# Modulated gated convolution with stick-breaking, latent and memory attention

A Trainium2 kernel in raw Bass, and a series of changes to it. Each change is traced through the code, then its result is given.

Five engine programs run in one Block and are ordered only by counting semaphores, with long loops turned into `Fori`. Weight chunks pass from sync into `WST`; scalar rounds them into `WH`, gpsimd subtracts the remainder into `WL`, and the tensor engine projects into `PS`. Attention does the same per head: `hi_head` and `lo_head` split queries, keys and values into float32r pairs, the tensor engine forms scores, and scalar writes a sigmoid or an exponential into one of the four `SC` slots. For the 16 `sbk` heads the vector engine scans each sigmoid row from the last key to the first against `ACC[:, 5, :]`, zeros followed by the triangle `LATER`, and subtracts neighbours. Probabilities are then transposed, split into `HH` and `HL`, multiplied by the values into `PS` banks 6 and 7, and joined by `lower` and `output`.

## The inputs

The reference program's inputs, by name, type and shape:

~~~text
x: float32 [1, 1024, 1024]
c: float32 [1, 1024]
a_mod_w: float32 [1, 1024, 3072]
a_mod_b: float32 [1, 3072]
a_norm_g: float32 [1, 1024]
a_w_in: float32 [1, 1024, 4096]
a_conv_w: float32 [1, 3, 1024]
a_w_out: float32 [1, 1024, 1024]
kv_mod_w: float32 [1024, 2048]
kv_mod_b: float32 [2048]
kv_norm_g: float32 [1024]
w_kv: float32 [1024, 2048]
b_mod_w: float32 [1, 1024, 3072]
b_mod_b: float32 [1, 3072]
b_norm_g: float32 [1, 1024]
b_w_qz: float32 [1, 1024, 2048]
b_w_out: float32 [1, 1024, 1024]
final_norm_g: float32 [1024]
mem_2: float32 [1, 256, 1024]
positions_2: int32 [1, 1024]
norm_g_l0_2: float32 [1024]
w_in_l0_2: float32 [1024, 1952]
q_norm_g_l0_2: float32 [384]
kv_norm_g_l0_2: float32 [256]
w_uq_l0_2: float32 [384, 1152]
w_ukv_l0_2: float32 [256, 1536]
mem_norm_g_l0_2: float32 [1024]
w_mem_kv_l0_2: float32 [1024, 512]
w_out_l0_2: float32 [1024, 1024]
norm_g_l1_2: float32 [1024]
w_in_l1_2: float32 [1024, 2048]
w_fnet_l1_2: float32 [4, 192, 192]
mem_norm_g_l1_2: float32 [1024]
w_mem_kv_l1_2: float32 [1024, 512]
w_out_l1_2: float32 [1024, 1024]
final_norm_g_2: float32 [1024]
~~~

## The kernel

This version passes the check below. Parts that the changes do not touch are left out, as marked.

~~~python
import math
from contextlib import ExitStack
import numpy as np
import concourse.bass as bass
import concourse.mybir as mybir
F32 = mybir.dt.float32
F32R = mybir.dt.float32r
I32 = mybir.dt.int32
ALU = mybir.AluOpType
ACT = mybir.ActivationFunctionType
AX = mybir.AxisListType
P = 128
D = 1024
KT = D // P
TOK = 1024
HALF = 512
EPS = 1e-6
HEAD = 64
SB_HEADS = 16
MLA_HEADS = 12
ROPE = 32
RH = ROPE // 2
MEM_HEADS = 4
N_MEM = 256
Q_LORA_T = 3
KV_LORA_T = 2
GATE0 = 8
L0_COLS = [0, 128, 256, 384, 512, 640, 672, 800] + [928 + P * j for j in range(8)]
STAGES = [("a_in", 32), ("a_out", 8), ("kv", 16), ("qz", 16), ("b_out", 8), ("l0", 16),
          ("uq", 9), ("ukv", 12), ("mem", 4), ("l0_out", 8)]
FIRST = {}
# ... lines 32 to 35 left out
CHUNKS = _n
COUNT = dict(STAGES)
KTILES = {"uq": Q_LORA_T, "ukv": KV_LORA_T}
VECTORS = [("c", 8), ("a_b", 24), ("kv_b", 16), ("b_b", 24), ("a_g", 8), ("kv_g", 8), ("b_g", 8),
           ("f1_g", 8), ("l0_g", 8), ("q_g", 3), ("ckv_g", 2), ("mem_g", 8), ("f2_g", 8),
           ("conv", 24), ("freq", 1)]
COL = {}
# ... lines 43 to 46 left out
NVEC = _n
TWO_PI = 2.0 * math.pi
# ... lines 49 to 51 left out
MAGIC = 1.5 * 2.0 ** 23
PI_F = float(np.nextafter(np.float32(math.pi), np.float32(0)))
SLOT_W = TOK + 4
LOOP = True
def repeat(eng, first, end, body):
    if LOOP and end - first > 1:
        with eng.Fori(first, end) as i:
            body(i)
    else:
        for i in range(first, end):
            body(i)
def build(nc, wall, vecs, xT, mod_a, mod_rest, pos, memT, out):
    ctx = ExitStack()
    def sb(name, shape, dt=F32):
        return ctx.enter_context(nc.sbuf_tensor(name, shape, dt))
    def sem(name):
        return ctx.enter_context(nc.semaphore(name))
    def dram(name, shape):
        return nc.dram_tensor(name, shape, F32, kind="Internal").ap()
# ... lines 71 to 82 left out
    with ctx:
        R = sb("R", [P, KT * TOK])
        HH = sb("HH", [P, KT * TOK], F32R)
        HL = sb("HL", [P, KT * TOK], F32R)
        WST = sb("WST", [P, 2, D])
        WH = sb("WH", [P, 2, D], F32R)
        WL = sb("WL", [P, 2, D], F32R)
        ACC = sb("ACC", [P, 6, TOK])
        XS = sb("XS", [P, 3, TOK])
        SC = sb("SC", [P, 4, SLOT_W])
        QH = sb("QH", [P, 2, TOK], F32R)
        QL = sb("QL", [P, 2, TOK], F32R)
        VV = sb("VV", [P, TOK], F32R)
        VS = sb("VS", [P, 2, TOK], F32R)
        IDF = sb("IDF", [P, P])
        IDR = sb("IDR", [P, P], F32R)
        ONE = sb("ONE", [P, P])
        LATER = sb("LATER", [P, P])
        VEC = sb("VEC", [P, NVEC])
        CS = sb("CS", [P, KT])
        MOD = sb("MOD", [P, 64])
        GS = sb("GS", [P, 24])
        SM = sb("SM", [P, 4, 8])
        COLS = sb("COLS", [P, 8, 4])
        PS = ctx.enter_context(nc.psum_tensor("PS", [P, 8, HALF], F32))
        vec_loaded = sem("vec_loaded")
        w_hi = sem("w_hi")
        w_lo = sem("w_lo")
        chunk_done = sem("chunk_done")
        psum_freed = sem("psum_freed")
        consts = sem("consts")
        consts_r = sem("consts_r")
        silu_c = sem("silu_c")
# ... lines 116 to 127 left out
        y_ready = sem("y_ready")
        y_stored = sem("y_stored")
        conv_seq = sem("conv_seq")
        tab_seq = sem("tab_seq")
        tab_stored = sem("tab_stored")
        sin_done = sem("sin_done")
        rope_seq = sem("rope_seq")
        cs_loaded = sem("cs_loaded")
        mem_loaded = sem("mem_loaded")
        qk_hi = sem("qk_hi")
        qk_lo = sem("qk_lo")
        s_done = sem("s_done")
        m_done = sem("m_done")
        nb_done = sem("nb_done")
        e_done = sem("e_done")
        rc_done = sem("rc_done")
        p_done = sem("p_done")
        scan_done = sem("scan_done")
        tr_done = sem("tr_done")
        th_done = sem("th_done")
        tl_done = sem("tl_done")
        av_done = sem("av_done")
        ob_done = sem("ob_done")
        oo_done = sem("oo_done")
        out_ready = sem("out_ready")
        x_loaded = [sem(f"x_loaded{i}") for i in range(8)]
        w_loaded = [sem(f"w_loaded{i}") for i in range(2)]
        xs_loaded = [sem(f"xs_loaded{i}") for i in range(3)]
        gate_loaded = [sem(f"gate_loaded{i}") for i in range(2)]
        es_stored = [sem(f"es_stored{i}") for i in range(2)]
        rope_stored = [sem(f"rope_stored{i}") for i in range(2)]
        o_stored = [sem(f"o_stored{i}") for i in range(2)]
        out_stored = [sem(f"out_stored{i}") for i in range(4)]
        def rk(k):
            return R[:, bass.ds(k * TOK, TOK)]
        def hk(h, k, n=TOK):
            return h[:, k * TOK:k * TOK + n]
        def two(ap):
            return ap.rearrange("p (a b) -> p a b", a=2)
        def chunk_psum(par, ntok=TOK):
            return PS[:, 2 * par:2 * par + 2, :] if ntok == TOK else PS[:, 2 * par, 0:ntok]
        def like(ap, ntok=TOK):
            return two(ap) if ntok == TOK else ap
        def vcol(name, k=0, n=1):
            return VEC[:, COL[name] + k:COL[name] + k + n]
        def work(s, n=TOK):
            return SC[:, s, 0:n]
        def xs(s, n=TOK, rows=P):
            return XS[0:rows, s, 0:n]
        def tiles(t):
            return t.rearrange("(m p) n -> m p n", p=P)
        def mem_tile(k):
            return ACC[:, 4 + k // 4, (k % 4) * N_MEM:(k % 4 + 1) * N_MEM]
        def wall_at(g):
            return wall[bass.ds(g, 1)].rearrange("a p n -> (a p) n")
        XSN = {}
        at = [0, 0, 0]
        def plan(stage, slots, dmas=None):
            for n, s in enumerate(slots):
                at[s] += 16 * (dmas[n] if dmas else 1)
                XSN[stage, n] = (s, at[s])
# ... lines 189 to 200 left out
        def xs_count(stage, n0, per, i):
            s, c = XSN[stage, n0]
            if (stage, n0 + per) not in XSN:
                return s, c
            return s, c + (XSN[stage, n0 + per][1] - c) * i
# ... lines 206 to 225 left out
        ES_END = tuple(es)
        G0 = {"b_out": 0, "l0_out": 64}
        TABLE_STEPS = 18
        ROPE_STEPS = 6
# ... lines 230 to 248 left out
        def th_count(a, h, t, half):
            return a.th0 + h * a.per + a.before[t] + half + 1
        def tl_count(a, h, t, half, last=False):
            n = a.tl0 + h * (a.per + a.vsteps) + a.vsteps + a.before[t] + half + 1
            return n + (a.vsteps if t == 7 and not last else 0)
        def v_count(a, h, step, first=False):
            if first:
                return a.tl0 + step + 1
            return a.tl0 + (h - 1) * (a.per + a.vsteps) + a.vsteps + a.before[7] + step + 1
        def heads_of(eng, a, body):
            body(0, 0, True, False)
            if a.heads % 2 == 0 and a.heads > 4:
                def pair(i):
                    body(2 * i + 1, 1, False, False)
                    body(2 * i + 2, 0, False, False)
                repeat(eng, 0, a.heads // 2 - 1, pair)
            else:
                for h in range(1, a.heads - 1):
                    body(h, h % 2, False, False)
            body(a.heads - 1, (a.heads - 1) % 2, False, True)
        def keys_by_queries(H, a, t, half):
            lo, hi = 4 * half, min(a.nkt[t], 4 * half + 4)
            hf, q = t // 4, (t % 4) * P
            v = H[:, 4096 * hf:4096 * hf + 4096].rearrange("p (k q) -> p k q", q=HALF)
            return v[:, lo:hi, q:q + P], hi - lo
        def v_parity(a, step, j, first=False):
            if first:
                return (a.tl0 + step) % 2
            odd = (a.per + a.vsteps) % 2
            return (a.tl0 + odd * (1 - j) + a.vsteps + a.before[7] + step) % 2
        def parity(a, t, half, j=0, last=False):
            odd = (a.per + a.vsteps) % 2
            extra = a.vsteps if t == 7 and not last else 0
            return (a.tl0 + odd * j + a.vsteps + a.before[t] + half + extra) % 2
        block = ctx.enter_context(nc.Block())
        @block.sync
        def _(sp):
            def xs_load(slot, dst, src):
                sp.dma_start(dst, src).then_inc(xs_loaded[slot], 16)
            def load_chunk(g, par):
                sp.wait_ge(w_lo, g - 1)
                sp.dma_start(WST[:, par, :], wall_at(g)).then_inc(w_loaded[par], 16)
            def stream(first, end):
                if (end - first) % 2:
                    load_chunk(first, first % 2)
                    first += 1
                def pair(i):
                    for j in range(2):
                        load_chunk(first + 2 * i + j, (first + j) % 2)
                repeat(sp, 0, (end - first) // 2, pair)
# ... lines 299 to 341 left out
            def rows(t, r, n):
                return t[bass.ds(r, n), :]
# ... lines 344 to 370 left out
            def store_out(a, h, hf, row0, dst):
                sp.wait_ge(oo_done, 2 * (a.head0 + h) + hf + 1)
                sp.dma_start(dst[bass.ds(row0 + HEAD * h, HEAD), hf * HALF:(hf + 1) * HALF],
                             ACC[0:HEAD, 2 + hf, 0:HALF]).then_inc(o_stored[hf], 16)
            def attend(a, dst, row0):
                load_head(a, 0)
                def head(h, j, first, last):
                    if not last:
                        load_head(a, h + 1)
                    if not first:
                        store_out(a, h - 1, 1, row0, dst)
                    store_out(a, h, 0, row0, dst)
                heads_of(sp, a, head)
                store_out(a, a.heads - 1, 1, row0, dst)
# ... lines 385 to 401 left out
            for k in range(Q_LORA_T):
                xs_load(k, xs(k), l0_d[k * P:(k + 1) * P, :])
            sp.dma_start(ACC[:, 4:6, :].rearrange("p a b -> p (a b)"), memT).then_inc(mem_loaded, 16)
            stream(FIRST["uq"] + 2, FIRST["ukv"] + 2)
            for s in range(2):
                sp.wait_ge(es_stored[s], ES0["ukv"][s])
                sp.dma_start(SC[0:6 * RH, s, 0:TOK], cs_d[s]).then_inc(cs_loaded, 16)
            qrope = q2_d[MLA_HEADS * HEAD:MLA_HEADS * (HEAD + ROPE), :]
            for b in range(3):
# ... lines 411 to 418 left out
                for s in range(2):
                    sp.wait_ge(rope_seq, ROPE_STEPS * b + 3 * s + 3)
                    dst = kr_d[RH * s:RH * s + RH, :] if b == 2 else \
                        qr_d[s][6 * RH * b:6 * RH * b + n, :]
                    sp.dma_start(dst, SC[0:n, 2 + s, 0:TOK]).then_inc(rope_stored[s], 16)
            for k in range(KV_LORA_T):
                if k == 0:
# ... lines 426 to 434 left out
                         SB_HEADS + MLA_HEADS + MEM_HEADS)
            stream(FIRST["l0_out"] + 2, CHUNKS)
            for k in range(8):
                sp.wait_ge(out_ready, k + 1)
                sp.dma_start(out[k], work(k % 4)).then_inc(out_stored[k % 4], 16)
            for s in range(4):
                sp.wait_ge(out_stored[s], 32)
        @block.gpsimd
        def _(pool):
            gp = nc.gpsimd
            gp.memset(ONE[:], 1.0).then_inc(consts, 1)
            gp.memset(IDF[:], 0.0).then_inc(consts, 1)
            pool.wait_ge(consts, 2)
            gp.affine_select(out=IDF[:], in_=IDF[:], compare_op=ALU.not_equal, fill=1.0, base=0,
                             pattern=[[-1, P]], channel_multiplier=1).then_inc(consts, 1)
            gp.affine_select(out=LATER[:], in_=ONE[:], compare_op=ALU.is_ge, fill=0.0, base=0,
                             pattern=[[1, P]], channel_multiplier=-1).then_inc(consts, 1)
            def lo_chunk(g, par):
                pool.wait_ge(w_hi, g + 1)
                gp.tensor_tensor(WL[:, par, :], WST[:, par, :], WH[:, par, :].bitcast(F32),
                                 ALU.subtract).then_inc(w_lo, 1)
            def lo_chunks(first, end):
                if (end - first) % 2:
                    lo_chunk(first, first % 2)
                    first += 1
                def pair(i):
                    for j in range(2):
                        lo_chunk(first + 2 * i + j, (first + j) % 2)
                repeat(pool, 0, (end - first) // 2, pair)
            def lo_head(a, h, j):
                g = 3 * (a.head0 + h)
                pool.wait_ge(qk_lo, g)
                pool.wait_ge(qk_hi, g + 1)
                if a.stacked:
                    q = QH[HEAD:P, j, :]
                    gp.tensor_tensor(q, XS[HEAD:P, 0, :], q.bitcast(F32), ALU.subtract)\
                        .then_inc(qk_lo, 1)
                else:
                    gp.tensor_tensor(QL[0:a.rows, j, :], XS[0:a.rows, 0, :],
                                     QH[0:a.rows, j, :].bitcast(F32), ALU.subtract)\
                        .then_inc(qk_lo, 1)
                pool.wait_ge(qk_lo, g + 1)
                pool.wait_ge(qk_hi, g + 2)
                r = P if a.stacked else a.rows
                gp.tensor_tensor(WL[0:r, j, 0:a.nk], XS[0:r, 1, 0:a.nk],
                                 WH[0:r, j, 0:a.nk].bitcast(F32), ALU.subtract).then_inc(qk_lo, 1)
                pool.wait_ge(qk_lo, g + 2)
                pool.wait_ge(qk_hi, g + 3)
                v = VV[HEAD:P, 0:a.nk]
                gp.tensor_tensor(v, XS[HEAD:P, 2, 0:a.nk], v.bitcast(F32), ALU.subtract)\
                    .then_inc(qk_lo, 1)
            lo_chunks(0, FIRST["b_out"])
            pool.wait_ge(w_lo, FIRST["b_out"])
            def lo_heads(a):
                lo_head(a, 0, 0)
                heads_of(pool, a, lambda h, j, first, last:
                         None if last else lo_head(a, h + 1, 1 - j))
            lo_heads(sbk)
            pool.wait_ge(qk_lo, 3 * SB_HEADS)
            lo_chunks(FIRST["b_out"], FIRST["l0_out"])
            pool.wait_ge(w_lo, FIRST["l0_out"])
            lo_heads(mla)
            lo_heads(mmx)
            pool.wait_ge(qk_lo, 3 * (SB_HEADS + MLA_HEADS + MEM_HEADS))
            lo_chunks(FIRST["l0_out"], CHUNKS)
        @block.scalar
        def _(act):
            sc = nc.scalar
            def stage(name, bodies, round_next=True):
                g0, n = FIRST[name], COUNT[name]
                def step(body, m, j, half, last):
                    g, par = g0 + m, (g0 + j) % 2
                    if round_next or not last:
                        act.wait_ge(w_loaded[1 - par], 16 * (half + par + 1))
                        act.wait_ge(chunk_done, g)
                        sc.activation(WH[:, 1 - par, :], WST[:, 1 - par, :], ACT.Copy)\
                            .then_inc(w_hi, 1)
                    body(m, j, g, par)
                begin = 0
                for end, body in bodies:
                    def pair(i, last=False):
                        for j in range(2):
                            step(body, 2 * i + j, j, (g0 + j) // 2 + i, last and j == 1)
# ... lines 518 to 525 left out
            def first_chunk(g):
                act.wait_ge(w_loaded[g % 2], 16 * (g // 2 + 1))
                sc.activation(WH[:, g % 2, :], WST[:, g % 2, :], ACT.Copy).then_inc(w_hi, 1)
# ... lines 529 to 538 left out
            def squares(name, k, src, ntok=TOK):
                act.wait_ge(acc_done, SQ[name][2] + k)
                sc.activation(work(k % 2, ntok), src, ACT.Square).then_inc(sq_done, 1)
            def rstd(name):
                act.wait_ge(stat_dve, 2 * STAT[name] + 2)
                sc.activation(SM[:, 2, :], SM[:, 1, :], ACT.Sqrt).then_inc(stat_act, 1)
            def hi_tiles(name, kts, src, shift=None, ntok=TOK, xs_stage=None, t_wait=True):
                for k in range(kts):
# ... lines 547 to 551 left out
                    if k == 0:
                        act.wait_ge(chunk_done, FIRST[name])
                    if shift is None:
                        sc.activation(hk(HH, k, ntok), src(k), ACT.Copy).then_inc(hi_ready, 1)
# ... lines 556 to 588 left out
            repeat(act, 1, 8, a_in)
            hi_tiles("a_out", 8, lambda k: xs(k % 3), xs_stage="y", t_wait=False)
            def out_squares(stat):
                def body(m, j, g, par):
                    act.wait_ge(psum_freed, g + 1)
                    act.wait_ge(acc_done, SQ[stat][2] + m)
                    sc.activation(work(j), rk(m), ACT.Square).then_inc(sq_done, 1)
                return body
# ... lines 597 to 603 left out
            def hi_head(a, h, j, which):
# ... lines 605 to 613 left out
                if not (isinstance(h, int) and h < 2):
                    act.wait_ge(s_done, 8 * (a.head0 + h - 1))
                r = P if a.stacked else a.rows
                if which == 0:
# ... lines 618 to 620 left out
            def scores_in(t, n):
                if n <= HALF:
                    return PS[:, 2 * (t % 2), 0:n]
                return PS[:, 2 * (t % 2):2 * (t % 2) + 2, :].rearrange("p a b -> p (a b)")[:, 0:n]
            def prob(a, h, t):
                u = 8 * (a.head0 + h) + t
                n = a.nkt[t] * P
                if a.causal:
                    act.wait_ge(s_done, u + 1)
                    sc.activation(SC[:, t % 4, 0:n], scores_in(t, n), ACT.Sigmoid, scale=-a.scale)\
                        .then_inc(e_done, 1)
                else:
                    act.wait_ge(nb_done, a.soft0 + 8 * h + t + 1)
                    sc.activation(SC[:, t % 4, 0:n], scores_in(t, n), ACT.Exp, scale=a.scale,
                                  bias=COLS[:, t, 1:2], accum_out=COLS[:, t, 2:3])\
                        .then_inc(e_done, 1)
            def hi_tile(a, h, j, t, last):
                for half in range(a.halves[t]):
                    dst, n = keys_by_queries(HH, a, t, half)
                    act.wait_ge(tr_done, tl_count(a, h, t, half, last))
                    src = PS[:, 4 + parity(a, t, half, j, last), 0:n * P].rearrange("p (k q) -> p k q", q=P)
                    sc.activation(dst, src, ACT.Copy).then_inc(th_done, 1)
            def lower(a, h, hf):
                act.wait_ge(av_done, 2 * (a.head0 + h) + hf + 1)
                act.wait_ge(oo_done, 2 * (a.head0 + h))
                sc.activation(ACC[0:HEAD, hf, 0:HALF], PS[HEAD:P, 6 + hf, :], ACT.Copy)\
                    .then_inc(ob_done, 1)
            def attend(a):
                for w in range(3):
                    hi_head(a, 0, 0, w)
                ahead = 2 if a.causal else 1
                for t in range(ahead):
                    prob(a, 0, t)
                def head(h, j, first, last):
                    for t in range(8):
                        if t + ahead < 8:
                            prob(a, h, t + ahead)
                        elif not last:
                            prob(a, h + 1, t + ahead - 8)
                        if t == 0 and not first:
                            lower(a, h - 1, 0)
                        hi_tile(a, h, j, t, last)
                        if t == 4 and not first:
                            lower(a, h - 1, 1)
                        if t in (1, 2, 3) and not last:
                            hi_head(a, h + 1, 1 - j, t - 1)
                heads_of(act, a, head)
                for hf in range(2):
                    lower(a, a.heads - 1, hf)
            attend(sbk)
            act.wait_ge(chunk_done, FIRST["b_out"])
            first_chunk(FIRST["b_out"])
            hi_tiles("b_out", 8, lambda k: xs(k % 3))
# ... lines 674 to 709 left out
            attend(mmx)
            act.wait_ge(chunk_done, FIRST["l0_out"])
            first_chunk(FIRST["l0_out"])
            hi_tiles("l0_out", 8, lambda k: xs(k % 3))
# ... lines 714 to 716 left out
        def _(dve):
            v = nc.vector
            def sum_clear(name):
                v.memset(work(2), 0.0).then_inc(acc_done, 1)
# ... lines 721 to 726 left out
            def stats(name, size, ntok=TOK):
                n, s = ntok // P, STAT[name]
                dve.wait_ge(stat_mm, 2 * s + 1)
                v.tensor_scalar(SM[:, 0, 0:n], PS[:, 4, 0:n], 1.0 / size, EPS, ALU.mult, ALU.add)\
                    .then_inc(stat_dve, 1)
                dve.wait_ge(stat_dve, 2 * s + 1)
                v.reciprocal(SM[:, 1, 0:n], SM[:, 0, 0:n]).then_inc(stat_dve, 1)
                dve.wait_ge(stat_mm, 2 * s + 2)
            def rstd_rows(ntok=TOK):
                return PS[:, 5:7, :] if ntok == TOK else PS[:, 5, 0:ntok]
            def normed(name, kts, src, tmp, gain, shift=None, ntok=TOK):
                def scaled(k):
                    if H0[name] + k >= 3:
                        dve.wait_ge(h_ready, H0[name] + max(0, k - 2))
                    v.scalar_tensor_tensor(out=like(tmp(k), ntok), in0=like(src(k), ntok),
                                           scalar=gain(k), in1=rstd_rows(ntok), op0=ALU.mult,
                                           op1=ALU.mult).then_inc(t_ready, 1)
                for k in range(min(2, kts)):
                    scaled(k)
# ... lines 746 to 750 left out
                    else:
                        v.scalar_tensor_tensor(out=hk(HL, k), in0=tmp(k), scalar=shift(k),
                                               in1=hk(HH, k).bitcast(F32), op0=ALU.add,
                                               op1=ALU.subtract).then_inc(h_ready, 1)
                    if k + 2 < kts:
                        scaled(k + 2)
            def mod_add(n, grp, kt, slot, count, first):
                dve.wait_ge(xs_loaded[slot], count)
                if first:
                    dve.wait_ge(acc_clear, 1 if isinstance(n, int) and n < 16 else 2)
                else:
                    dve.wait_ge(mod_acc, n - (1 if isinstance(n, int) and n < 16 else 5))
                v.scalar_tensor_tensor(out=ACC[:, grp, :], in0=xs(slot), scalar=kt,
                                       in1=ACC[:, grp, :], op0=ALU.mult, op1=ALU.add)\
                    .then_inc(mod_acc, 1)
            dve.wait_ge(consts, 4)
            v.tensor_copy(IDR[:], IDF[:]).then_inc(consts_r, 1)
            v.memset(ACC[:, 0:2, :], 0.0).then_inc(acc_clear, 1)
            sum_clear("a_in")
            dve.wait_ge(silu_c, 1)
            for n in range(16):
                slot, count = XSN["mod_a", n]
                mod_add(n, n % 2, CS[:, n // 2:n // 2 + 1], slot, count, n < 2)
                if n % 2:
                    sum_add("a_in", n // 2, n // 2 % 2)
            dve.wait_ge(mod_mm, 1)
            v.tensor_tensor(MOD[:, 0:16], PS[:, 7, 0:16], vcol("a_b", 0, 16), ALU.add)\
                .then_inc(mod_ready, 1)
            dve.wait_ge(mod_ready, 1)
            v.scalar_tensor_tensor(out=GS[:, 0:8], in0=MOD[:, 8:16], scalar=1.0,
                                   in1=vcol("a_g", 0, 8), op0=ALU.add, op1=ALU.mult)\
                .then_inc(mod_ready, 1)
            v.memset(ACC[:], 0.0).then_inc(acc_clear, 1)
            stats("a_in", D)
            dve.wait_ge(mod_ready, 2)
# ... lines 786 to 789 left out
            dve.wait_ge(xs_loaded[s_], c_)
            v.tensor_copy(SC[0:rr, 0, 0:TOK], XS[0:rr, 0, :].bitcast(I32)).then_inc(tab_seq, 1)
            dve.wait_ge(tab_seq, 1)
            v.tensor_scalar(SC[0:rr, 1, 0:TOK], SC[0:rr, 0, 0:TOK], VEC[0:rr, COL["freq"]:COL["freq"] + 1],
                            None, ALU.mult).then_inc(tab_seq, 1)
            for n, turn in enumerate((0.0, 0.25)):
                ang, k_, r_ = (SC[0:rr, i, 0:TOK] for i in (1, 2, 3))
                b_ = 2 + 7 * n
                dve.wait_ge(tab_seq, b_)
                v.tensor_scalar(k_, ang, 1.0 / TWO_PI, turn, ALU.mult, ALU.add).then_inc(tab_seq, 1)
                dve.wait_ge(tab_seq, b_ + 1)
                v.tensor_scalar(k_, k_, MAGIC, MAGIC, ALU.add, ALU.subtract).then_inc(tab_seq, 1)
                dve.wait_ge(tab_seq, b_ + 2)
                if n:
                    dve.wait_ge(sin_done, 1)
                v.scalar_tensor_tensor(out=r_, in0=k_, scalar=-C1, in1=ang, op0=ALU.mult,
                                       op1=ALU.add).then_inc(tab_seq, 1)
                for i, part in enumerate((C2, C3)):
                    dve.wait_ge(tab_seq, b_ + 3 + i)
                    v.scalar_tensor_tensor(out=r_, in0=k_, scalar=-part, in1=r_, op0=ALU.mult,
                                           op1=ALU.add).then_inc(tab_seq, 1)
                dve.wait_ge(tab_seq, b_ + 5)
                v.tensor_scalar(r_, r_, turn * TWO_PI, PI_F, ALU.add, ALU.min).then_inc(tab_seq, 1)
                dve.wait_ge(tab_seq, b_ + 6)
                v.tensor_scalar(r_, r_, -PI_F, None, ALU.max).then_inc(tab_seq, 1)
            dve.wait_ge(sin_done, 2)
            v.memset(SC[:, 1, 0:2], 0.0).then_inc(acc_clear, 1)
            dve.wait_ge(acc_clear, 3)
            def a_in(c, first):
                def mods(i0):
                    for i in range(i0, i0 + 3):
                        slot, _ = XSN["mod_rest", i]
                        count = XSN["mod_rest", i][1] + 32 * c
                        mod_add(16 + 6 * c + i, i, CS[:, bass.ds(c, 1)], slot, count, first)
# ... lines 824 to 830 left out
                tap = lambda i: VEC[:, bass.ds(COL["conv"] + 8 * i + c, 1)]
                v.tensor_scalar(t, cu[:, 2:2 + TOK], tap(2), None, ALU.mult).then_inc(conv_seq, 1)
                for i in (1, 0):
                    dve.wait_ge(conv_seq, 3 * c + 2 - i)
                    v.scalar_tensor_tensor(out=t, in0=cu[:, i:i + TOK], scalar=tap(i), in1=t,
                                           op0=ALU.mult, op1=ALU.add).then_inc(conv_seq, 1)
                mods(0)
                dve.wait_ge(chunk_done, 4 * c + 3)
                dve.wait_ge(conv_seq, 3 * c + 3)
                v.tensor_tensor(two(t), chunk_psum(0), two(t), ALU.mult).then_inc(psum_freed, 1)
                mods(3)
                dve.wait_ge(psum_freed, 4 * c + 4)
                v.tensor_tensor(t, t, work(3), ALU.mult).then_inc(y_ready, 1)
            a_in(0, True)
            repeat(dve, 1, 8, lambda c: a_in(c, False))
# ... lines 846 to 853 left out
            def lo_tiles(name, stage):
                for k in range(8):
                    dve.wait_ge(hi_ready, H0[name] + k + 1)
                    v.tensor_tensor(hk(HL, k), xs(k % 3), hk(HH, k).bitcast(F32), ALU.subtract)\
                        .then_inc(h_ready, 1)
            def out_chunks(name, stat, gate):
                g0, n = FIRST[name], COUNT[name]
                def pair(i):
                    for j in range(2):
                        m, par = 2 * i + j, (g0 + j) % 2
                        dve.wait_ge(chunk_done, g0 + m + 1)
                        v.scalar_tensor_tensor(out=two(rk(m)), in0=chunk_psum(par),
                                               scalar=gate(m), in1=two(rk(m)), op0=ALU.mult,
                                               op1=ALU.add).then_inc(psum_freed, 1)
                        sum_add(stat, m, j)
                repeat(dve, 0, n // 2, pair)
# ... lines 870 to 878 left out
            def row_max(a, h, t):
                u = 8 * (a.head0 + h) + t
                s = a.soft0 + 8 * h + t
                dve.wait_ge(s_done, u + 1)
                src = PS[:, 2 * (t % 2):2 * (t % 2) + 2, :] if a.nk > HALF else \
                    PS[:, 2 * (t % 2), 0:a.nk]
                v.reduce_max(COLS[:, t, 0:1], src, AX.XY if a.nk > HALF else AX.X)\
                    .then_inc(m_done, 1)
                dve.wait_ge(m_done, s + 1)
                v.tensor_scalar(COLS[:, t, 1:2], COLS[:, t, 0:1], -a.scale, None, ALU.mult)\
                    .then_inc(nb_done, 1)
            def probs(a, h, t):
                u = 8 * (a.head0 + h) + t
                n = a.nkt[t] * P
                if a.causal:
                    dve.wait_ge(e_done, u + 1)
                    v.memset(SC[:, t % 4, n:n + 1], 1.0).then_inc(scan_done, 1)
                    s = SC[:, t % 4, 0:n]
                    v.tensor_tensor_scan(s[:, ::-1], s[:, ::-1], ACC[:, 5, TOK - n:][:, ::-1], 1.0,
                                         ALU.mult, ALU.max).then_inc(scan_done, 1)
                    dve.wait_ge(scan_done, 2 * u + 2)
                    v.tensor_tensor(s, SC[:, t % 4, 1:n + 1], s, ALU.subtract).then_inc(p_done, 1)
                else:
                    dve.wait_ge(e_done, u + 1)
                    v.reciprocal(COLS[:, t, 3:4], COLS[:, t, 2:3]).then_inc(rc_done, 1)
                    dve.wait_ge(rc_done, a.soft0 + 8 * h + t + 1)
                    v.tensor_scalar(SC[:, t % 4, 0:n], SC[:, t % 4, 0:n], COLS[:, t, 3:4], None,
                                    ALU.mult).then_inc(p_done, 1)
            def lo_half(a, h, j, t, half, last):
                hi, n = keys_by_queries(HH, a, t, half)
                lo, _ = keys_by_queries(HL, a, t, half)
                dve.wait_ge(th_done, th_count(a, h, t, half))
                src = PS[:, 4 + parity(a, t, half, j, last), 0:n * P].rearrange("p (k q) -> p k q", q=P)
                v.tensor_tensor(lo, src, hi.bitcast(F32), ALU.subtract).then_inc(tl_done, 1)
            def v_tiles(a, h, j, first=False):
                for step in range(a.vsteps):
                    n = min(HALF, a.nk - HALF * step)
                    c = v_count(a, h, step, first)
                    dve.wait_ge(tr_done, c)
                    v.tensor_copy(VS[:, j, HALF * step:HALF * step + n],
                                  PS[:, 4 + v_parity(a, step, j, first), 0:n].bitcast(F32R))\
                        .then_inc(tl_done, 1)
            def output(a, h, hf):
                g = a.head0 + h
                dve.wait_ge(ob_done, 2 * g + hf + 1)
                dve.wait_ge(o_stored[hf], 16 * g)
                v.tensor_tensor(ACC[0:HEAD, 2 + hf, 0:HALF], PS[0:HEAD, 6 + hf, :],
                                ACC[0:HEAD, hf, 0:HALF], ALU.add).then_inc(oo_done, 1)
            def attend(a):
                v_tiles(a, 0, 0, True)
                if a.causal:
                    probs(a, 0, 0)
                else:
                    row_max(a, 0, 0)
                    row_max(a, 0, 1)
                    probs(a, 0, 0)
                def head(h, j, first, last):
                    for t in range(8):
                        nxt = (h, t + 1) if t < 7 else (h + 1, 0)
                        nxt2 = (h, t + 2) if t < 6 else (h + 1, t - 6)
                        if t < 7 or not last:
                            probs(a, *nxt)
                        if t == 7 and not last:
                            v_tiles(a, h + 1, 1 - j)
                        if t == 0 and not first:
                            output(a, h - 1, 0)
                        lo_half(a, h, j, t, 0, last)
                        if not a.causal and (t < 6 or not last):
                            row_max(a, *nxt2)
                        if a.halves[t] == 2:
                            lo_half(a, h, j, t, 1, last)
                        if t == 4 and not first:
                            output(a, h - 1, 1)
                heads_of(dve, a, head)
                for hf in range(2):
                    output(a, a.heads - 1, hf)
            v.memset(ACC[:, 5, 0:TOK - P], 0.0).then_inc(acc_clear, 1)
            v.tensor_copy(ACC[:, 5, TOK - P:], LATER[:]).then_inc(acc_clear, 1)
            dve.wait_ge(acc_clear, 5)
            attend(sbk)
            def products(name, stage):
                def product(k):
                    s, c = XSN[stage, k]
                    dve.wait_ge(xs_loaded[s], c)
                    dve.wait_ge(gate_loaded[k % 2], G0[name] + 16 * (k // 2 + 1))
                    v.tensor_tensor(xs(k % 3), xs(k % 3), work(k % 2), ALU.mult)\
                        .then_inc(t_ready, 1)
                product(0)
                for k in range(8):
                    if k + 1 < 8:
                        product(k + 1)
                    dve.wait_ge(hi_ready, H0[name] + k + 1)
                    v.tensor_tensor(hk(HL, k), xs(k % 3), hk(HH, k).bitcast(F32), ALU.subtract)\
                        .then_inc(h_ready, 1)
# ... lines 973 to 992 left out
            for b in range(3):
# ... lines 994 to 1000 left out
                if b:
                    for s in range(2):
                        dve.wait_ge(rope_stored[s], 16 * b)
                v.tensor_tensor(o1, t1, cos, ALU.mult).then_inc(rope_seq, 1)
                v.tensor_tensor(m, t2, sin, ALU.mult).then_inc(rope_seq, 1)
                dve.wait_ge(rope_seq, r0 + 2)
                v.tensor_tensor(o1, o1, m, ALU.subtract).then_inc(rope_seq, 1)
                v.tensor_tensor(o2, t2, cos, ALU.mult).then_inc(rope_seq, 1)
                dve.wait_ge(rope_seq, r0 + 4)
                v.tensor_tensor(m, t1, sin, ALU.mult).then_inc(rope_seq, 1)
                dve.wait_ge(rope_seq, r0 + 5)
                v.tensor_tensor(o2, o2, m, ALU.add).then_inc(rope_seq, 1)
            dve.wait_ge(rope_stored[0], 48)
            sum_clear("ukv")
# ... lines 1015 to 1036 left out
        def _(pe):
            t_ = nc.tensor
            def mod_columns(groups, done):
                for grp in range(groups):
                    for f in range(8):
                        last = t_.matmul(PS[:, 7, 8 * grp + f:8 * grp + f + 1],
                                         ACC[:, grp, f * P:(f + 1) * P], ONE[:, 0:1],
                                         start=True, stop=True)
                last.then_inc(mod_mm, 1)
            def stats(name, ntok=TOK):
                _, c, a0 = SQ[name]
                s, n = STAT[name], ntok // P
                pe.wait_ge(acc_done, a0 + 1 + c)
                for t in range(n):
                    last = t_.matmul(PS[:, 4, t:t + 1], SC[:, 2, t * P:(t + 1) * P], ONE[:, 0:1],
                                     start=True, stop=True)
                last.then_inc(stat_mm, 1)
                pe.wait_ge(stat_act, s + 1)
                for t in range(n):
                    last = t_.matmul(PS[:, 5 + t // 4, (t % 4) * P:(t % 4 + 1) * P],
                                     SM[:, 2, t:t + 1].to_broadcast([P, P]), IDF[:],
                                     start=True, stop=True)
                last.then_inc(stat_mm, 1)
# ... lines 1060 to 1080 left out
                def pair(i):
                    for j in range(2):
                        chunk(name, g0 + 2 * i + j, (g0 + j) % 2, False, ntok)
# ... lines 1084 to 1086 left out
            def scores(a, h, j, t, start=False):
                g = a.head0 + h
                u = 8 * g + t
                if t == 0:
                    pe.wait_ge(qk_lo, 3 * g + 2)
                if not (isinstance(u, int) and u < 2):
                    pe.wait_ge(e_done, u - 1)
                n = a.nkt[t] * P
                q = slice(t * P, (t + 1) * P)
# ... lines 1096 to 1104 left out
            def bank_free(c):
                if not (isinstance(c, int) and c <= 2):
                    pe.wait_ge(tl_done, c - 2)
            def transpose_v(a, h, j, first=False):
                g = a.head0 + h
                pe.wait_ge(qk_lo, 3 * g + 3)
                for step in range(a.vsteps):
                    bank_free(v_count(a, h, step, first))
# ... lines 1113 to 1118 left out
            def transpose_p(a, h, j, t, half, last_head):
                g = a.head0 + h
                if half == 0:
                    pe.wait_ge(p_done, 8 * g + t + 1)
                bank_free(tl_count(a, h, t, half, last_head))
                for k in range(4 * half, min(4 * half + 4, a.nkt[t])):
# ... lines 1125 to 1127 left out
                last.then_inc(tr_done, 1)
            def values(a, h, j, hf, part, last_head=False):
                g = a.head0 + h
                n = a.nkt[4 * hf + 3]
                each = (n + 3) // 4
                if part == 0:
                    t, half = 4 * hf + 3, a.halves[4 * hf + 3] - 1
                    pe.wait_ge(tl_done, tl_count(a, h, t, half, last_head))
                    if not (isinstance(h, int) and g == 0):
                        pe.wait_ge(oo_done, 2 * g + hf - 1)
                for k in range(each * part, min(n, each * part + each)):
                    c0 = max(0, k * P - hf * HALF) if a.causal else 0
                    for i, H in enumerate((HH, HL)):
                        base = 4096 * hf + HALF * k
                        last = t_.matmul(PS[:, 6 + hf, c0:HALF], VS[:, j, k * P:(k + 1) * P],
                                         H[:, base + c0:base + HALF], start=(k == 0 and i == 0),
                                         stop=(k == n - 1 and i == 1))
                    if k == n - 1:
                        last.then_inc(av_done, 1)
            def attend(a):
                transpose_v(a, 0, 0, True)
                scores(a, 0, 0, 0)
                scores(a, 0, 0, 1)
                def head(h, j, first, last):
                    for t in range(8):
                        if t == 7 and not last:
                            transpose_v(a, h + 1, 1 - j)
                        transpose_p(a, h, j, t, 0, last)
                        if t < 6:
                            scores(a, h, j, t + 2)
                        elif not last:
                            scores(a, h + 1, 1 - j, t - 6)
                        if a.halves[t] == 2:
                            transpose_p(a, h, j, t, 1, last)
                        if t >= 4:
                            values(a, h, j, 0, t - 4, last)
                        elif not first:
                            values(a, h - 1, 1 - j, 1, t)
                heads_of(pe, a, head)
                for part in range(4):
                    values(a, a.heads - 1, (a.heads - 1) % 2, 1, part, True)
            pe.wait_ge(consts, 4)
            pe.wait_ge(mod_acc, 16)
            mod_columns(2, 1)
            stats("a_in")
            project("a_in")
            pe.wait_ge(mod_acc, 16 + 48)
            mod_columns(6, 2)
            project("a_out")
            stats("kv")
            project("kv")
            project("qz")
            pe.wait_ge(consts_r, 1)
            pe.wait_ge(psum_freed, FIRST["b_out"])
            attend(sbk)
            project("b_out")
            stats("x3")
# ... lines 1185 to 1191 left out
            project("mem", N_MEM)
            pe.wait_ge(psum_freed, FIRST["l0_out"])
            attend(mla)
            attend(mmx)
            project("l0_out")
            stats("final")
def kernel(**inputs):
# ... lines 1199 to 1218 left out
    def columns(vec):
        return vec.reshape(-1, P).T
    freq = (1.0 / (np.float32(10000.0) ** (np.arange(0, ROPE, 2, dtype=np.float32) / np.float32(ROPE))))
    vecs = np.concatenate([
# ... lines 1223 to 1227 left out
        np.tile(freq.astype(np.float32), P // RH)[:, None]], axis=1)
# ... lines 1229 to 1240 left out
    args = [nc.dram_tensor(k, v.shape, mybir.dt.from_np(v.dtype), kind="ExternalInput").ap()
            for k, v in arrays.items()]
    out = nc.dram_tensor("out", (KT, P, TOK), F32, kind="ExternalOutput").ap()
# ... lines 1244 to 1248 left out
~~~

## The check

Each version is built for the chip and then run in the instruction-level simulator with its race detector on. The run must end, and the outputs must be finite and agree with the reference within bounds. A version can fail by a data race (a PSUM bank conflict among them), a semaphore race, a deadlock, NaN or inf, wrong values, a read of memory that it has not written, or a refusal by the build. The simulator fills memory that was never written with NaN and refuses most reads of bytes that still belong to an earlier tile.

## Change 1, to the kernel above

~~~diff
--- before.py
+++ after.py
@@ -952,9 +952,8 @@
                 heads_of(dve, a, head)
                 for hf in range(2):
                     output(a, a.heads - 1, hf)
-            v.memset(ACC[:, 5, 0:TOK - P], 0.0).then_inc(acc_clear, 1)
-            v.tensor_copy(ACC[:, 5, TOK - P:], LATER[:]).then_inc(acc_clear, 1)
-            dve.wait_ge(acc_clear, 5)
+            v.memset(ACC[:, 5, :], 0.0).then_inc(acc_clear, 1)
+            dve.wait_ge(acc_clear, 4)
             attend(sbk)
             def products(name, stage):
                 def product(k):
@@ -1166,7 +1165,7 @@
                 heads_of(pe, a, head)
                 for part in range(4):
                     values(a, a.heads - 1, (a.heads - 1) % 2, 1, part, True)
-            pe.wait_ge(consts, 4)
+            pe.wait_ge(consts, 3)
             pe.wait_ge(mod_acc, 16)
             mod_columns(2, 1)
             stats("a_in")
~~~

The change fills all of ACC[:, 5, :] with zeros instead of zeros followed by LATER, waits for acc_clear at 4, and lowers the tensor engine's consts wait to 3. Two things are to be checked: whether consts at 3 guarantees that ONE and IDF are written, and whether the scan in probs still applies the causal mask to the diagonal block with these ACC values.

Gpsimd raises `consts` four times: the memset of `ONE`, the memset of `IDF`, then, after `pool.wait_ge(consts, 2)`, the selects into `IDF` and into `LATER`. The Trainium skill, page "TensorE: Matmul & The Clock Gate", states that each Q7 core is strict FIFO. Both selects cover the same 128 partitions, so the third increment belongs to `IDF`, and at 3 both `ONE` and `IDF` are written. The vector wait for 4 is met, and `acc_clear` reaches 4 with the clears of `ACC[:, 0:2, :]`, `ACC[:]`, `SC[:, 1, 0:2]` and the new memset.

The scan starts at 1.0 and runs from the last key to the first: state times `s`, then the maximum with `ACC[:, 5, ...]`. `LATER` holds 1 where the key index is at least the query index. That 1 pins the state at 1, and the following subtraction gives 1 − 1 = 0.

With zeros the maximum changes nothing, since sigmoids are not negative. For query 0, whose 128 keys should all weigh 0, the last key weighs 1 − `s`, and the others take weights as well. Future keys enter the output, which is finite and wrong.

Verdict: it gives wrong values.

Result: the version gave wrong values.

~~~text
output 0 (1, 1024, 1024): relative error 1.134e+00 (under 2e-2 is asked for); farthest at (0, 373, 423): 10.261237144470215 for -7.602973937988281
~~~

## Change 2, to the kernel above

~~~diff
--- before.py
+++ after.py
@@ -97,7 +97,6 @@
         IDF = sb("IDF", [P, P])
         IDR = sb("IDR", [P, P], F32R)
         ONE = sb("ONE", [P, P])
-        LATER = sb("LATER", [P, P])
         VEC = sb("VEC", [P, NVEC])
         CS = sb("CS", [P, KT])
         MOD = sb("MOD", [P, 64])
@@ -140,6 +139,7 @@
         m_done = sem("m_done")
         nb_done = sem("nb_done")
         e_done = sem("e_done")
+        mask_done = sem("mask_done")
         rc_done = sem("rc_done")
         p_done = sem("p_done")
         scan_done = sem("scan_done")
@@ -447,8 +447,6 @@
             pool.wait_ge(consts, 2)
             gp.affine_select(out=IDF[:], in_=IDF[:], compare_op=ALU.not_equal, fill=1.0, base=0,
                              pattern=[[-1, P]], channel_multiplier=1).then_inc(consts, 1)
-            gp.affine_select(out=LATER[:], in_=ONE[:], compare_op=ALU.is_ge, fill=0.0, base=0,
-                             pattern=[[1, P]], channel_multiplier=-1).then_inc(consts, 1)
             def lo_chunk(g, par):
                 pool.wait_ge(w_hi, g + 1)
                 gp.tensor_tensor(WL[:, par, :], WST[:, par, :], WH[:, par, :].bitcast(F32),
@@ -463,7 +461,6 @@
                 repeat(pool, 0, (end - first) // 2, pair)
             def lo_head(a, h, j):
                 g = 3 * (a.head0 + h)
-                pool.wait_ge(qk_lo, g)
                 pool.wait_ge(qk_hi, g + 1)
                 if a.stacked:
                     q = QH[HEAD:P, j, :]
@@ -483,18 +480,36 @@
                 v = VV[HEAD:P, 0:a.nk]
                 gp.tensor_tensor(v, XS[HEAD:P, 2, 0:a.nk], v.bitcast(F32), ALU.subtract)\
                     .then_inc(qk_lo, 1)
+            def mask(a, h, t, last=False):
+                u = 8 * (a.head0 + h) + t
+                pool.wait_ge(e_done, u + 1)
+                pool.wait_ge(qk_lo, 3 * (h + (2 if t == 7 and not last else 1)))
+                s = SC[:, t % 4, t * P:t * P + P]
+                gp.affine_select(out=s, in_=s, compare_op=ALU.is_gt, fill=1.0, base=0,
+                                 pattern=[[-1, P]], channel_multiplier=1).then_inc(mask_done, 1)
+                gp.memset(SC[:, t % 4, t * P + P:t * P + P + 1], 1.0).then_inc(mask_done, 1)
             lo_chunks(0, FIRST["b_out"])
             pool.wait_ge(w_lo, FIRST["b_out"])
-            def lo_heads(a):
+            lo_head(sbk, 0, 0)
+            def head(h, j, first, last):
+                if first:
+                    for t in range(2):
+                        mask(sbk, h, t)
+                for t in range(8):
+                    if t < 6:
+                        mask(sbk, h, t + 2, last)
+                    elif not last:
+                        mask(sbk, h + 1, t - 6)
+                    if t == 4 and not last:
+                        pool.wait_ge(mask_done, 2 * (8 * h + 7))
+                        lo_head(sbk, h + 1, 1 - j)
+            heads_of(pool, sbk, head)
+            lo_chunks(FIRST["b_out"], FIRST["l0_out"])
+            pool.wait_ge(w_lo, FIRST["l0_out"])
+            for a in (mla, mmx):
                 lo_head(a, 0, 0)
                 heads_of(pool, a, lambda h, j, first, last:
                          None if last else lo_head(a, h + 1, 1 - j))
-            lo_heads(sbk)
-            pool.wait_ge(qk_lo, 3 * SB_HEADS)
-            lo_chunks(FIRST["b_out"], FIRST["l0_out"])
-            pool.wait_ge(w_lo, FIRST["l0_out"])
-            lo_heads(mla)
-            lo_heads(mmx)
             pool.wait_ge(qk_lo, 3 * (SB_HEADS + MLA_HEADS + MEM_HEADS))
             lo_chunks(FIRST["l0_out"], CHUNKS)
         @block.scalar
@@ -763,7 +778,7 @@
                 v.scalar_tensor_tensor(out=ACC[:, grp, :], in0=xs(slot), scalar=kt,
                                        in1=ACC[:, grp, :], op0=ALU.mult, op1=ALU.add)\
                     .then_inc(mod_acc, 1)
-            dve.wait_ge(consts, 4)
+            dve.wait_ge(consts, 3)
             v.tensor_copy(IDR[:], IDF[:]).then_inc(consts_r, 1)
             v.memset(ACC[:, 0:2, :], 0.0).then_inc(acc_clear, 1)
             sum_clear("a_in")
@@ -891,12 +906,11 @@
                 u = 8 * (a.head0 + h) + t
                 n = a.nkt[t] * P
                 if a.causal:
-                    dve.wait_ge(e_done, u + 1)
-                    v.memset(SC[:, t % 4, n:n + 1], 1.0).then_inc(scan_done, 1)
+                    dve.wait_ge(mask_done, 2 * (u + 1))
                     s = SC[:, t % 4, 0:n]
-                    v.tensor_tensor_scan(s[:, ::-1], s[:, ::-1], ACC[:, 5, TOK - n:][:, ::-1], 1.0,
-                                         ALU.mult, ALU.max).then_inc(scan_done, 1)
-                    dve.wait_ge(scan_done, 2 * u + 2)
+                    v.tensor_tensor_scan(s[:, ::-1], s[:, ::-1], ACC[:, 5, 0:n], 1.0, ALU.mult,
+                                         ALU.add).then_inc(scan_done, 1)
+                    dve.wait_ge(scan_done, u + 1)
                     v.tensor_tensor(s, SC[:, t % 4, 1:n + 1], s, ALU.subtract).then_inc(p_done, 1)
                 else:
                     dve.wait_ge(e_done, u + 1)
@@ -952,9 +966,8 @@
                 heads_of(dve, a, head)
                 for hf in range(2):
                     output(a, a.heads - 1, hf)
-            v.memset(ACC[:, 5, 0:TOK - P], 0.0).then_inc(acc_clear, 1)
-            v.tensor_copy(ACC[:, 5, TOK - P:], LATER[:]).then_inc(acc_clear, 1)
-            dve.wait_ge(acc_clear, 5)
+            v.memset(ACC[:, 5, :], 0.0).then_inc(acc_clear, 1)
+            dve.wait_ge(acc_clear, 4)
             attend(sbk)
             def products(name, stage):
                 def product(k):
@@ -1166,7 +1179,7 @@
                 heads_of(pe, a, head)
                 for part in range(4):
                     values(a, a.heads - 1, (a.heads - 1) % 2, 1, part, True)
-            pe.wait_ge(consts, 4)
+            pe.wait_ge(consts, 3)
             pe.wait_ge(mod_acc, 16)
             mod_columns(2, 1)
             stats("a_in")
~~~

The change moves causal masking from LATER and the vector engine's scan to a mask function on gpsimd, signalled by mask_done, and has the scan add zeros from ACC[:, 5, 0:n]. Two things are to be checked: whether the order of mask and lo_head calls lets every wait be met, and whether select, memset and scan together give the same masked products in SC.

In head h, gpsimd issues masks through tile 6, then `lo_head(sbk, h + 1, 1 - j)`, then tile 7, then tiles 0 and 1 of head h + 1. Tiles 0 to 6 await `qk_lo` at 3(h + 1), all issued earlier. Tile 7 awaits 3(h + 2), which includes the `lo_head` just before it; in head 15 `last` lowers this to 48 = 3·16. `pool.wait_ge(mask_done, 2 * (8 * h + 7))` counts two per tile through tile 6, so 64-row subtractions start after the 128-row masks. Scalar calls `hi_head` for head h + 1 at t = 1, 2, 3, ahead of `prob` for tile 6, so no wait points forward. The `qk_lo` wait dropped from `lo_head` is covered: the `sbk` masks already awaited that count, and in `mla` and `mmx` scalar raises the next head's `qk_hi` after `hi_tile` of tile 0, which follows `transpose_v` and its wait for `qk_lo` at 3g + 3.

The select keeps a sigmoid where p − i > 0 and writes 1.0 elsewhere in the diagonal block; the memset writes 1.0 in the next column. Vector waits for `mask_done` at 2(u + 1). Its scan multiplies and adds `ACC[:, 5, 0:n]`, zero once `acc_clear` is 4. Masked keys stay at 1 and subtract to 0, while earlier keys hold products of kept sigmoids, whose differences become the weights. `scan_done` rises once per tile, matching u + 1, and the three `consts` increments meet both waits for 3.

Verdict: it passes the check.

Result: the version passed the check.

## Change 3, on top of change 2

~~~diff
--- before.py
+++ after.py
@@ -461,6 +461,7 @@
                 repeat(pool, 0, (end - first) // 2, pair)
             def lo_head(a, h, j):
                 g = 3 * (a.head0 + h)
+                pool.wait_ge(qk_lo, g)
                 pool.wait_ge(qk_hi, g + 1)
                 if a.stacked:
                     q = QH[HEAD:P, j, :]
@@ -497,7 +498,7 @@
                         mask(sbk, h, t)
                 for t in range(8):
                     if t < 6:
-                        mask(sbk, h, t + 2, last)
+                        mask(sbk, h, t + 2)
                     elif not last:
                         mask(sbk, h + 1, t - 6)
                     if t == 4 and not last:
~~~

The change restores the opening wait on qk_lo in lo_head and stops passing last to mask for tiles t + 2. Two things are to be checked: whether the restored count g is reached by qk_lo increments issued before each lo_head call, and whether the qk_lo count that mask awaits for tile 7 of the final head is reached by increments issued before it.

`lo_head` adds 3 to `qk_lo` per head. Gpsimd issues it for head 0 first and then for head h + 1 inside head h. When it opens for head h + 1, the restored count is g = 3(h + 1), the sum of the h + 1 calls issued before it. For the first `mla` head it is 48 = 3·16. Those counts are all covered by earlier increments.

In `mask`, `last` now keeps its default False, so tile 7 asks for 3(h + 2) in every head. In heads 0 to 14 the `lo_head` at `t == 4` stands ahead of tile 7 at t = 5. In head 15, `if t == 4 and not last` skips the call: tile 7 asks for 3·17 = 51, and sixteen heads have given 48. The next three increments are in `lo_head(a, 0, 0)` for `mla`, further down the same program.

Gpsimd thus waits for itself. `mask_done` stops at 2·127 = 254, vector's `probs` waits for 256, `p_done` stops at 127, `transpose_p` waits for 128, and scalar's `hi_tile` waits for that transpose.

Verdict: it deadlocks.

Result: the version deadlocked.

~~~text
DeadlockException: Deadlock detected!
simulate(): machine quiescent with 13 timeline(s) still parked — deadlock:
  Core 0: PL waits for an instruction of its own.
  The program has branches, so an instruction said to be still to come may never run.
  Core 0: PL is stuck at I-1197 (RegisterMove, just before kernel.py:489): qk_lo (Sem130) is 48 and must be >= 51. PL I-1221 (TensorTensor, kernel.py:471) would add 1, but comes 13 instructions after this wait, on the same engine; 23 more instructions would add to it.
  Core 0: ACT is stuck at I-2109 (Activation, kernel.py:658): tr_done (Sem139) is 222 and must be >= 223. PE I-7176 (Matmult, kernel.py:1139) would add 1, but comes 4 instructions after I-7172, where PE is stuc
~~~
